# A change to a kernel

A Trainium2 kernel in raw Bass. Each change is traced through the code before it is run; then its result is given, and at the end why.

## The inputs

From the reference program:

~~~python
D_MODEL = 2048
BATCH = 1
SEQ = 256
DEPTH = 2
N_MIXERS = 4
DEEPNORM_ALPHA = (2.0 * DEPTH) ** 0.25
DEEPNORM_BETA = (8.0 * DEPTH) ** -0.25
LN_EPS = 1e-5
D_FF = 4 * D_MODEL
NEG_INF = -1e30
LRU_WIDTH = D_MODEL
LRU_BLOCKS = 8
LRU_BLOCK_W = LRU_WIDTH // LRU_BLOCKS
CONV_WIDTH = 4
LRU_C = 8.0
ATTN_HEAD_DIM = 128
ATTN_HEADS = D_MODEL // ATTN_HEAD_DIM
MOBA_BLOCK = 256
MOBA_TOPK = 3
MOBA_Q_CHUNK = 16
ROPE_THETA = 500000.0
ROPE_DIM = ATTN_HEAD_DIM // 4
RWKV_HEAD_DIM = 64
RWKV_HEADS = D_MODEL // RWKV_HEAD_DIM
RWKV_DECAY_LORA = 96
RWKV_AAA_LORA = 96
RWKV_GATE_LORA = 256
RWKV_LNX_EPS = 64e-5
POOL_WINDOWS = (2, 4, 8, 16)
POOL_GROUPS = len(POOL_WINDOWS)
POOL_GROUP_W = D_MODEL // POOL_GROUPS
kernel_name = "hybrid_rglru_moba_rwkv7_pool_deepnorm"
~~~

The reference program's inputs, by name, type and shape:

~~~text
x: float32 [1, 256, 2048]
ln_g: float32 [2, 2, 2048]
ln_b: float32 [2, 2, 2048]
mlp_w1: float32 [2, 2048, 8192]
mlp_w2: float32 [2, 8192, 2048]
rg_w_in: float32 [1, 2048, 4096]
rg_conv_w: float32 [1, 4, 2048]
rg_conv_b: float32 [1, 2048]
rg_gate_a_w: float32 [1, 8, 256, 256]
rg_gate_a_b: float32 [1, 8, 256]
rg_gate_x_w: float32 [1, 8, 256, 256]
rg_gate_x_b: float32 [1, 8, 256]
rg_lambda: float32 [1, 2048]
rg_w_out: float32 [1, 2048, 2048]
moba_w_qkv: float32 [1, 2048, 6144]
moba_w_out: float32 [1, 2048, 2048]
rwkv_mu: float32 [0, 6, 2048]
rwkv_w_rkv: float32 [0, 3, 2048, 2048]
rwkv_w0: float32 [0, 2048]
rwkv_w_w1: float32 [0, 2048, 96]
rwkv_w_w2: float32 [0, 96, 2048]
rwkv_a0: float32 [0, 2048]
rwkv_a_w1: float32 [0, 2048, 96]
rwkv_a_w2: float32 [0, 96, 2048]
rwkv_g_w1: float32 [0, 2048, 256]
rwkv_g_w2: float32 [0, 256, 2048]
rwkv_k_k: float32 [0, 2048]
rwkv_k_a: float32 [0, 2048]
rwkv_r_k: float32 [0, 32, 64]
rwkv_lnx_g: float32 [0, 2048]
rwkv_lnx_b: float32 [0, 2048]
rwkv_w_out: float32 [0, 2048, 2048]
pool_w: float32 [0, 4, 512, 512]
pool_scale: float32 [0, 2048]
~~~

## The kernel

This version passes the check below. Parts that the changes do not touch are left out, as marked.

~~~python
from contextlib import ExitStack
import numpy as np
import concourse.bass as bass
from concourse import mybir
F32 = mybir.dt.float32
F32R = mybir.dt.float32r
ALU = mybir.AluOpType
ACT = mybir.ActivationFunctionType
AX_X = mybir.AxisListType.X
P = 128
T = 256
D = 2048
NC = D // P
HALVES = T // P
GROUP = 4
NG = NC // GROUP
COLS = GROUP * P
KCH = 2
BLOCKS = NC // KCH
BLK = KCH * COLS
STAGE = 4
SPLITS = 8
AHEAD = 7
D_FF = 8192
SLABS = D_FF // D
# ... lines 26 to 33 left out
QK_SCALE = 128 ** -0.5
# ... lines 35 to 37 left out
B_G = B_GATES + BLOCKS
B_RO = B_G + NG * BLOCKS
B_MLP0 = B_RO + NG * BLOCKS
B_QKV = B_MLP0 + 2 * SLABS * NG * BLOCKS
B_MO = B_QKV + 3 * NG * BLOCKS
B_MLP1 = B_MO + NG * BLOCKS
B_END = B_MLP1 + 2 * SLABS * NG * BLOCKS
SLAB_BLOCKS = 2 * NG * BLOCKS
T_U, T_G, T_RO, T_MLP0, T_MO, T_MLP1 = 0, 4, 8, 12, 44, 48
R_X, R_CONV, R_RO, R_LN0, R_SQ0, R_LN1, R_ATT, R_LN2, R_SQ1 = 0, 8, 16, 24, 32, 64, 72, 80, 88
LATE = AHEAD + BLOCKS - 1
START = AHEAD + 2
NEXT = LATE + 3
STEPS = 2 * NG
# ... lines 52 to 57 stand in the diff
def build_trunk(nc, x, ln_g, ln_b, mlp_w1, mlp_w2, rg_w_in, rg_conv_w, rg_conv_b, rg_gate_a_w,
                rg_gate_a_b, rg_gate_x_w, rg_gate_x_b, rg_lambda, rg_w_out, moba_w_qkv, moba_w_out,
                rope, out):
    with ExitStack() as ctx:
        def sb(name, shape, dt=F32):
            return ctx.enter_context(nc.sbuf_tensor(name, shape, dt))
        def sem(name):
            return ctx.enter_context(nc.semaphore(name))
        xin = sb("xin", [P, NC, 2, T], F32R)
        hid = sb("hid", [P, NC, 2, T], F32R)
        gate = sb("gate", [P, NC * T])
        f1 = sb("f1", [P, NC * T])
        f2 = sb("f2", [P, NC * T])
        f3 = sb("f3", [P, NC * T])
        wst = sb("wst", [P, STAGE, BLK])
        wh = sb("wh", [P, SPLITS, BLK], F32R)
        wl = sb("wl", [P, SPLITS, BLK], F32R)
        prm = sb("prm", [P, 256])
        ident = sb("ident", [P, P])
        eps = sb("eps", [P, 1])
        ones = sb("ones", [P, P])
        maskt = sb("maskt", [P, 3 * P])
# ... lines 80 to 83 left out
        tok = sb("tok", [P, 3, HALVES])
        stat = sb("stat", [P, 4, 8])
        ps = ctx.enter_context(nc.psum_tensor("ps", [P, 8, 512], F32))
# ... lines 87 to 90 left out
        qg = f3[:, 0:1024].rearrange("p (c t) -> p c t", t=T)
        kg = f3[:, 1024:2048].rearrange("p (c t) -> p c t", t=T)
        vg = f3[:, 2048:3072].rearrange("p (a n) -> p a n", a=HALVES)
        rot = f3[:, 3072:4096].rearrange("p (c t) -> p c t", t=T)
        sqr = f2[:, 0:1024].rearrange("p (q n) -> p q n", q=GROUP)
# ... lines 96 to 102 stand in the diff
        diag = f2[:, 0:4 * P].rearrange("p (h k n) -> p h k n", h=HALVES, k=2)
        norm_t = f3[:, :].rearrange("p (c t) -> p c t", t=T)
        std, rstd, shift = tok[:, 0, :], tok[:, 1, :], tok[:, 2, :]
# ... lines 106 to 112 left out
        wl_done = sem("wl_done")
        mm_done = sem("mm_done")
        pair_ready = sem("pair_ready")
        psum_free = sem("psum_free")
# ... lines 117 to 126 left out
        hl_copied = sem("hl_copied")
# ... lines 128 to 142 left out
        prepped = sem("prepped")
# ... lines 144 to 153 left out
        ln_inv = sem("ln_inv")
        z_dve = sem("z_dve")
        z_pool = sem("z_pool")
# ... lines 157 to 162 stand in the diff
        att_link = sem("att_link")
        bias_ready = sem("bias_ready")
# ... lines 165 to 172 stand in the diff
        out_link = sem("out_link")
        q_ready = sem("q_ready")
        out_shift = sem("out_shift")
        diag_ready = sem("diag_ready")
        out_sum = sem("out_sum")
        out_act = sem("out_act")
        out_done = sem("out_done")
# ... lines 180 to 185 stand in the diff
            return ps[:, 4 + k % 4, :].rearrange("p (c t) -> p c t", t=T)
        def cols_of(w, first):
            return w.rearrange("(b k p) n -> b p k n", k=KCH, p=P)[:, :, :, bass.ds(first, COLS)]
        block = ctx.enter_context(nc.Block())
        @block.sync
        def _(sp):
            def load_block(src, kb, b):
                slot = kb % STAGE
                if b is not None:
                    sp.wait_ge(wl_done, b - (STAGE - 1))
                sp.dma_start(wst[:, slot, :].rearrange("p (k n) -> p k n", k=KCH), src)\
                  .then_inc(stage_full[slot], 16)
            def load_turn(w, col, b, also={}):
                col = sp.snap(col)
                src = cols_of(w, col)
                for kb in range(BLOCKS):
                    if kb in also:
                        also[kb]()
                    load_block(src[kb], kb, b + kb)
# ... lines 205 to 247 left out
            def load_mlp(layer, b0, sq0, free):
# ... lines 249 to 262 left out
                def load_w2_pair(s, b, also):
                    slab = sp.snap(s + 0)
                    for n, (t, kb) in enumerate(W2_ORDER):
                        if n in also:
                            also[n]()
                        src = w2[bass.ds(slab, 1), kb * KCH * P:(kb + 1) * KCH * P, t * COLS:(t + 1) * COLS]
                        load_block(src.rearrange("s (k p) n -> p (s k) n", p=P), n, b + n)
                with sp.Fori(0, SLABS) as s:
# ... lines 271 to 274 left out
                    for t in range(2, NG):
                        load_turn(mlp_w1[layer], s * D + t * COLS, b0 + s * SLAB_BLOCKS + t * BLOCKS, squares(t - 2))
                    bw = b0 + NG * BLOCKS + s * SLAB_BLOCKS
                    load_w2_pair(s, bw, {**squares(2), **{BLOCKS + n: f for n, f in squares(3).items()}})
                    with sp.Fori(2, NG) as t:
# ... lines 280 to 291 stand in the diff
                for g in range(1, NG):
                    sp.wait_ge(out_done, h * (NG - 1) + g)
                    cols = slice(g * COLS, (g + 1) * COLS)
                    sp.dma_start(out[0, h * P:(h + 1) * P, cols], res[:, h, cols]).then_inc(stored, 16)
            sp.wait_ge(stored, 16 * HALVES * NG)
        @block.gpsimd
        def _(pool):
            pool.memset(ident[:, :], 0.0).then_inc(consts, 1)
            pool.memset(ones[:, :], 1.0 / D).then_inc(consts, 1)
            pool.memset(maskt[:, :], 0.0).then_inc(consts, 1)
# ... lines 302 to 315 left out
        def _(pe):
            one_by_one = [(n, low) for n in range(GROUP) for low in range(2)]
            by_twos = [(n, low) for m in range(0, GROUP, 2) for low in range(2) for n in (m, m + 1)]
            def turn(src, half, b, ready, between={}, halved=False):
                dst = banks(half)
                for kb in range(BLOCKS):
                    if kb in between:
                        between[kb]()
                    pe.wait_ge(pair_ready, ready + (kb + 1))
                    if halved and kb == 0:
                        pe.wait_ge(first_lo, 1)
                    else:
                        pe.wait_ge(wl_done, b + kb + 1)
                    for c in range(kb * KCH, (kb + 1) * KCH):
                        if halved and c == 1:
                            pe.wait_ge(wl_done, 1)
                        s = c // KCH % SPLITS
                        for n, low in (by_twos if kb == 0 else one_by_one):
                            w = slice(c % KCH * COLS + n * P, c % KCH * COLS + (n + 1) * P)
                            if low:
                                mm = pe.matmul(dst[:, n, 0:T], wl[:, s, w], src[:, c, 0, :],
                                               start=False, stop=(c == NC - 1))
# ... lines 338 to 357 stand in the diff
                    for kb in range(BLOCKS):
                        if a == 0:
                            pe.wait_ge(pair_ready, ready + (kb + 1))
# ... lines 361 to 367 stand in the diff
                                norm_unit(n, 0, kb - 3)
                    if a == 0:
                        mm.then_inc(ln_half, 1)
            def pair(src, b, ready, free):
                for j in range(2):
                    pe.wait_ge(psum_free, free + (j - 1))
                    turn(src, j, b + j * BLOCKS, ready)
            def input_pair(k):
                pe.wait_ge(x_loaded[k], 16)
                if k >= 4:
                    pe.wait_ge(pair_ready, R_X + k - 3)
# ... lines 379 to 403 left out
            for gt in range(4):
# ... lines 405 to 409 left out
                for half in range(2):
# ... lines 411 to 414 left out
                    for nl in range(2):
                        n = (gt // 2) * 4 + half * 2 + nl
                        for vc in range(2):
                            o = half * 4 + nl * 2 + vc
                            o_ap = dst[:, o // 2, (o % 2) * T:(o % 2 + 1) * T]
                            for kk in range(2):
# ... lines 421 to 424 left out
                                mm = pe.matmul(o_ap, wl[:, s, w], hid[:, c, 0, :], start=False,
                                               stop=(kk == 1))
                    mm.then_inc(mm_done, 1)
            pe.wait_ge(sig_done, 3)
            with pe.Fori(0, NG // 2) as h:
                for j in range(2):
                    if j == 1:
                        pe.wait_ge(sig_done, 4)
                    pe.wait_ge(psum_free, h * 2 + (T_G + j - 1))
                    turn(xin, j, B_G + h * (2 * BLOCKS) + j * BLOCKS, R_X)
# ... lines 435 to 441 stand in the diff
                    if g < 2:
                        pe.wait_ge(z_dve, Z_DVE * n + g + 1)
# ... lines 444 to 450 left out
                        pe.wait_ge(v_done, STEPS * n + g + 1)
                for q in range(GROUP):
# ... lines 453 to 496 stand in the diff
                        pe.wait_ge(h0_ready, NG * n + kb // 2 + 1)
                    pe.wait_ge(pair_ready, ready + (kb + 1))
                    pe.wait_ge(wl_done, b + kb + 1)
                    for c in range(kb * KCH, (kb + 1) * KCH):
                        for part, low in ((0, 0), (1, 0), (0, 1)):
                            for a in range(HALVES):
# ... lines 503 to 508 stand in the diff
                pe.wait_ge(q_ready, 1)
                for h in range(HALVES):
                    pe.matmul(ps[:, h, :], ident[:, :], bias_row[:, 0:COLS], start=True, stop=False)
# ... lines 512 to 516 left out
            def last_pair(b, ready, free, n):
                pe.wait_ge(psum_free, free - 1)
                token_turn(hid, 0, b, ready)
                pe.wait_ge(psum_free, free)
                last_token_turn(b + BLOCKS, ready, n)
                if n == 3:
# ... lines 523 to 548 stand in the diff
                               ready_h + s * (2 * NG), free + NG + s * (2 * NG) + 2)
                def w1(s):
                    with pe.Fori(0, NG // 2) as h:
# ... lines 552 to 558 left out
                out = b0 + NG * BLOCKS + s * SLAB_BLOCKS
                free_out = free + NG + s * 2 * NG
                w2_pair(s)
# ... lines 562 to 614 stand in the diff
        def _(act):
            def split_hi(b, turn_no, off):
                slot = off % STAGE
                act.wait_ge(stage_full[slot], turn_no * (16 * BLOCKS // STAGE) + 16 * (off // STAGE + 1))
                if not (isinstance(b, int) and b + off < SPLITS):
                    act.wait_ge(mm_done, b + (off - (SPLITS - 1)))
                act.activation(wh[:, off % SPLITS, :], wst[:, slot, :], ACT.Copy).then_inc(wh_done, 1)
            def splits(b, turn_no, lo=AHEAD, hi=AHEAD + BLOCKS):
                for off in range(lo, hi):
                    split_hi(b, turn_no, off)
            def take_hl(half, b, dst, done):
                act.wait_ge(mm_done, b + BLOCKS)
                act.activation(dst, banks(half)[:, :, T:2 * T], ACT.Copy).then_inc(done, 1)
            first = cols_of(rg_w_in[0], D)
# ... lines 629 to 732 left out
            def last_pair(b, no, n):
# ... lines 734 to 750 left out
                if n == 3:
                    output_half(1)
                    for h in range(HALVES):
                        act.wait_ge(out_sum, h + 1)
                        act.activation(res[:, h, 0:COLS], ps[:, h, :], ACT.Copy).then_inc(out_act, 1)
                        act.wait_ge(out_act, h + 1)
                        act.dma_start(out[0, h * P:(h + 1) * P, 0:COLS], res[:, h, 0:COLS]).then_inc(stored, 16)
                    return
                norm_value(n, 0, 3)
                for g in range(NG):
                    norm_value(n, 1, g)
# ... lines 762 to 770 stand in the diff
                    act.wait_ge(sq_turned, sq + s * NG + t + 1)
                    act.activation(hid[:, t * GROUP:(t + 1) * GROUP, 0, :], sq_t, ACT.Copy).then_inc(sq_hi, 1)
                def w1_turns(s):
                    for t in range(NG):
                        b, no = b0 + s * SLAB_BLOCKS + t * BLOCKS, b0 // BLOCKS + s * (2 * NG) + t
# ... lines 776 to 779 left out
                        act.wait_ge(mm_done, b + BLOCKS)
                        if t:
                            act.wait_ge(sq_turned, sq + s * NG + t)
                        for a in range(HALVES):
                            by_part = sqr.rearrange("p q (c a r) -> p a c q r", c=GROUP, a=HALVES)[:, a]
# ... lines 785 to 798 left out
                if n == 3:
                    act.wait_ge(prepped, NG * (n + 1))
                    for dst, src in ((gain_row, ln_g), (bias_row, ln_b)):
                        act.dma_start(dst, src[1, 1:2, :].to_broadcast([P, D])).then_inc(rows_loaded, 16)
                w1_turns(s)
                w2_turns(s, 2)
                out = b0 + NG * BLOCKS + s * SLAB_BLOCKS + 2 * BLOCKS
# ... lines 806 to 840 stand in the diff
        def _(dve):
            def split_lo(b, off):
                dve.wait_ge(wh_done, b + (off + 1))
                if not (isinstance(b, int) and b + off < SPLITS):
                    dve.wait_ge(mm_done, b + (off - (SPLITS - 1)))
                dve.tensor_tensor(wl[:, off % SPLITS, :], wst[:, off % STAGE, :], wh[:, off % SPLITS, :],
                                  ALU.subtract).then_inc(wl_done, 1)
            def splits(b, lo=AHEAD, hi=AHEAD + BLOCKS):
                for off in range(lo, hi):
                    split_lo(b, off)
            def add_hh(half, dst, copied, n):
                dve.wait_ge(copied, n)
                return dve.tensor_tensor(dst, dst, banks(half)[:, :, 0:T], ALU.add)
# ... lines 854 to 982 left out
            def cols_for(g):
                return slice(g * COLS, (g + 1) * COLS)
            def prepare(n, g):
                if n < 0:
                    dve.wait_ge(x_again[g], 16)
                    dve.tensor_scalar(res[:, :, cols_for(g)], res[:, :, cols_for(g)], ALPHA, None, ALU.mult)\
                       .then_inc(prepped, 1)
                else:
                    dve.wait_ge(rows_loaded, 32 * (n + 1))
                    dve.wait_ge(xt_done, STEPS * (n + 2))
                    dve.scalar_tensor_tensor(
                        out=res[:, :, cols_for(g)], in0=res[:, :, cols_for(g)], scalar=ALPHA,
                        in1=gain_row[:, cols_for(g)].unsqueeze(1).to_broadcast([P, HALVES, COLS]),
                        op0=ALU.mult, op1=ALU.mult).then_inc(res_link, 1)
                    dve.wait_ge(res_link, NG * n + g + 1)
                    dve.scalar_tensor_tensor(
                        out=res[:, :, cols_for(g)],
                        in0=bias_row[:, cols_for(g)].unsqueeze(1).to_broadcast([P, HALVES, COLS]), scalar=ALPHA,
                        in1=res[:, :, cols_for(g)], op0=ALU.mult, op1=ALU.add).then_inc(prepped, 1)
            def add_turn(half, b, cols):
                dve.wait_ge(mm_done, b + BLOCKS)
                dve.tensor_tensor(res[:, :, cols], res[:, :, cols], banks(half)[:, 0:HALVES, :], ALU.add)\
                   .then_inc(psum_free, 1)
            def statistics(g, free):
                dve.wait_ge(psum_free, free)
                for h in range(HALVES):
                    dve.bn_stats(bnst[:, h, g, :], res[:, h, cols_for(g)]).then_inc(ln_stat, 1)
            def last_turn(b, free, n):
# ... lines 1011 to 1083 left out
                splits(b, BLOCKS + 4, BLOCKS + 5)
                split_norm(1, 2)
                splits(b, BLOCKS + 5, BLOCKS + 6)
# ... lines 1087 to 1095 stand in the diff
                        last_turn(b, free + t, n)
                        return
                    splits(b, START, LATE)
                    dve.wait_ge(prepped, NG * n + t + 1)
# ... lines 1100 to 1102 left out
            def mlp(b0, sq, free, n):
# ... lines 1104 to 1155 left out
                for t in range(NG):
# ... lines 1157 to 1168 left out
                    if n == 3 and t == 0:
                        dve.wait_ge(rows_loaded, 32 * 4)
                        dve.wait_ge(ln_stat, 8 * n + HALVES)
                        dve.tensor_tensor(res[:, :, cols_for(0)], res[:, :, cols_for(0)],
                                          gain_row[:, cols_for(0)].unsqueeze(1).to_broadcast([P, HALVES, COLS]),
                                          ALU.mult).then_inc(q_ready, 1)
            out_unit(B_RO, T_RO, 0)
            mlp(B_MLP0, 0, T_MLP0, 1)
            cos_t = ropet[:, 0:1, :].to_broadcast([32, GROUP, T])
# ... lines 1178 to 1233 stand in the diff
        "rg_gate_a_b", "rg_gate_x_w", "rg_gate_x_b", "rg_lambda", "rg_w_out", "moba_w_qkv", "moba_w_out"]
def rope_table():
    inv = np.float32(500000.0) ** (-np.arange(0, 32, 2, dtype=np.float32) / np.float32(32))
# ... lines 1237 to 1255 left out
~~~

## The check

Each version is built for the chip and then run in the instruction-level simulator with its race detector on. The run must end, and the outputs must be finite and agree with the reference within bounds. A version can fail by a data race, a semaphore race, a deadlock, NaN or inf, wrong values, a read of memory that it has not written, or a refusal by the build. The simulator fills memory that was never written with NaN and refuses most reads of bytes that still belong to an earlier tile. The race detector takes semaphore waits and drains, with what follows from them, as order. Queue order serves between TensorE's matmuls and transposes, except in the row-tile case below; on another engine it does not order a compute instruction's write after an earlier compute instruction's read, whatever the distance. It also counts as data races, when nothing orders them, two engines on one PSUM bank and 32-partition quadrant, reads included; two matmuls from different row tiles of one tiling mode into one bank and quadrant; and two Pool instructions in which different Q7 cores both read or both write the same 16 partitions, the cores being counted from each operand's start partition. A wait on an engine's compute instruction covers its earlier compute instructions. Most reads of SBUF or PSUM bytes last written under another tensor's name are refused, padding included.

## Change 1, to the kernel above

~~~diff
--- before.py
+++ after.py
@@ -52,6 +52,8 @@
 BEGUN = 6
 Z_DVE = NG + 2
 HELD = BLOCKS - KCH
+MOVES = 16 * GROUP * GROUP
+PV_AT = BLOCKS
 W2_ORDER = [(t, kb) for lo, hi in ((0, HELD), (HELD, BLOCKS)) for t in range(2) for kb in range(lo, hi)]
 W2_DONE = [W2_ORDER.index((t, BLOCKS - 1)) + 1 for t in range(2)]
 C_LNG, C_LNB, C_CONVW, C_CONVB, C_BA, C_BX, C_LAM = 0, 64, 128, 192, 208, 224, 240
@@ -96,7 +98,11 @@
         quad = f2[:, 1024:2048].rearrange("p (i n) -> p i n", i=GROUP)
         sq_t = f2[:, 2048:3072].rearrange("p (c t) -> p c t", t=T)
         cosd = f2[:, 3072:4096].rearrange("p (c t) -> p c t", t=T)
+        qk_out = f2[:, 0:1024].rearrange("p (q n) -> p q n", q=GROUP)
+        qk_quad = f3[:, 3072:4096].rearrange("p (i n) -> p i n", i=GROUP)
         prob = f2[:, 0:1536].rearrange("p (h n) -> p h n", n=3 * P)
+        prob_out = f2[:, 1536:3072].rearrange("p (q n) -> p q n", q=GROUP)
+        prob_quad = f2[:, 0:1536].rearrange("p (i n) -> p i n", i=GROUP)
         probt = f2[:, 1536:3072].rearrange("p (h n) -> p h n", n=3 * P)
         res = f1[:, :].rearrange("p (a n) -> p a n", a=HALVES)
         gain_row, bias_row = gate[:, 0:D], gate[:, D:2 * D]
@@ -157,6 +163,8 @@
         v_done = sem("v_done")
         x_hi = sem("x_hi")
         h0_ready = sem("h0_ready")
+        qk_evict = sem("qk_evict")
+        qk_moved = sem("qk_moved")
         qk_link = sem("qk_link")
         qk_ready = sem("qk_ready")
         scores_done = sem("scores_done")
@@ -165,8 +173,8 @@
         exp_done = sem("exp_done")
         p_ready = sem("p_ready")
         v_stored = sem("v_stored")
-        pt_done = sem("pt_done")
-        pt_copied = sem("pt_copied")
+        p_moved = sem("p_moved")
+        pt_ready = sem("pt_ready")
         pv_done = sem("pv_done")
         pv_hi = sem("pv_hi")
         rows_loaded = sem("rows_loaded")
@@ -180,6 +188,9 @@
         stored = sem("stored")
         by_quad = nc.dram_tensor("sq_by_quad", (P, HALVES * COLS), F32, kind="Internal").ap()
         to_quad = by_quad.rearrange("(q t) (i n) -> i t q n", q=GROUP, i=GROUP)
+        def part_moves(dst, src, of):
+            return [(dst[q * 32:(q + 1) * 32, i, :], src[i * 32:(i + 1) * 32, q, :])
+                    for i in of for q in range(GROUP)]
         def banks(half):
             return ps[:, 4 * half:4 * half + 4, :]
         def xt_bank(k):
@@ -280,12 +291,29 @@
                         load_w2(s, t, bw + t * BLOCKS)
             load_rows(0)
             load_mlp(0, B_MLP0, 0, T_MLP0)
-            with sp.Fori(0, NG) as g:
-                for part in range(3):
-                    load_turn(moba_w_qkv[0], part * D + g * COLS,
-                              B_QKV + (3 * g + part) * BLOCKS)
+            def move_qk(g, part):
+                sp.wait_ge(qk_evict, HALVES * (2 * g + part + 1))
+                if 2 * g + part:
+                    sp.wait_ge(qk_ready, 2 * g + part)
+                for dst, src in part_moves(qk_quad, qk_out, (0, 1)):
+                    sp.dma_start(dst, src).then_inc(qk_moved, 16)
+            def move_p(g):
+                sp.wait_ge(p_ready, g + 1)
+                for dst, src in part_moves(prob_quad, prob_out, (0, 1)):
+                    sp.dma_start(dst, src).then_inc(p_moved, 16)
+            for g in range(NG):
+                k_before = {2: lambda: move_qk(g - 1, 1)} if g else {}
+                p_before = {BLOCKS - 1: lambda: move_p(g - 1)} if g else {}
+                for part, also in enumerate((k_before, p_before, {2: lambda: move_qk(g, 0)})):
+                    load_turn(moba_w_qkv[0], part * D + g * COLS, B_QKV + (3 * g + part) * BLOCKS, also)
             load_rows(1)
-            with sp.Fori(0, NG) as t:
+            for n, (t, kb) in enumerate(W2_ORDER):
+                if n == 2:
+                    move_qk(NG - 1, 1)
+                if n == 2 * BLOCKS - 1:
+                    move_p(NG - 1)
+                load_block(cols_of(moba_w_out[0], t * COLS)[kb], n, B_MO + n)
+            with sp.Fori(2, NG) as t:
                 load_turn(moba_w_out[0], t * COLS, B_MO + t * BLOCKS)
             load_mlp(1, B_MLP1, SLABS * NG, T_MLP1)
             for h in range(HALVES):
@@ -338,20 +366,23 @@
                             else:
                                 pe.matmul(dst[:, n, :], wh[:, s, w], src[:, c, :, :], start=(c == 0), stop=False)
                     mm.then_inc(mm_done, 1)
-            def token_step(src, half, a, c, part, low, at=None):
+            def token_step(src, first, a, c, part, low, at=None):
                 s = (c // KCH if at is None else at) % SPLITS
                 w = slice(c % KCH * COLS, (c % KCH + 1) * COLS)
-                return pe.matmul(banks(half)[:, a, :], src[:, c, part, a * P:(a + 1) * P],
+                dst = ps[:, first + a, :]
+                return pe.matmul(dst, src[:, c, part, a * P:(a + 1) * P],
                                  (wl if low else wh)[:, s, w], start=(c == 0 and part + low == 0),
                                  stop=(c == NC - 1 and low == 1))
-            def token_turn(src, half, b, ready):
+            def token_turn(src, first, b, ready, between={}):
                 for kb in range(BLOCKS):
+                    if kb in between:
+                        between[kb]()
                     pe.wait_ge(pair_ready, ready + (kb + 1))
                     pe.wait_ge(wl_done, b + kb + 1)
                     for c in range(kb * KCH, (kb + 1) * KCH):
                         for part, low in ((0, 0), (1, 0), (0, 1)):
                             for a in range(HALVES):
-                                mm = token_step(src, half, a, c, part, low)
+                                mm = token_step(src, first, a, c, part, low)
                     mm.then_inc(mm_done, 1)
             def last_token_turn(b, ready, n):
                 for a in range(HALVES):
@@ -361,7 +392,7 @@
                             pe.wait_ge(wl_done, b + kb + 1)
                         for c in range(kb * KCH, (kb + 1) * KCH):
                             for part, low in ((0, 0), (1, 0), (0, 1)):
-                                mm = token_step(hid, 1, a, c, part, low)
+                                mm = token_step(hid, 4, a, c, part, low)
                         if a == 1:
                             mm.then_inc(mm_done, 1)
                             if n < 3 and 3 <= kb < 3 + NG:
@@ -435,7 +466,7 @@
             def token_pair(src, b, ready, free):
                 for j in range(2):
                     pe.wait_ge(psum_free, free + (j - 1))
-                    token_turn(src, j, b + j * BLOCKS, ready)
+                    token_turn(src, 4 * j, b + j * BLOCKS, ready)
             def norm_unit(n, h, g):
                 if h == 0:
                     bank = 6 + g % 2
@@ -453,44 +484,17 @@
                     c = g * GROUP + q
                     mm = pe.transpose(ps[:, bank, q * P:(q + 1) * P], res[:, h, c * P:(c + 1) * P], ident[:, :])
                 mm.then_inc(xt_done, 1)
-            def half_of(bank_row, h):
-                return bank_row.rearrange("p (k t) -> p k t", k=2)[:, :, h * P:(h + 1) * P]
             def begin_with_first_half(n, b, free):
                 pe.wait_ge(psum_free, free - 1)
                 for kb in range(BEGUN):
                     pe.wait_ge(h0_ready, NG * n + kb // 2 + 1)
                     pe.wait_ge(wh_done, b + kb + 1)
                     for c in range(kb * KCH, (kb + 1) * KCH):
-                        if n == 1:
-                            for m in range(GROUP):
-                                w = slice(c % KCH * COLS + m * P, c % KCH * COLS + (m + 1) * P)
-                                pe.matmul(half_of(ps[:, m, :], 0), wh[:, c // KCH % SPLITS, w], xin[:, c, :, 0:P],
-                                          start=(c == 0), stop=False)
-                        else:
-                            for part in range(2):
-                                token_step(xin, 0, 0, c, part, 0)
+                        for part in range(2):
+                            token_step(xin, 0, 0, c, part, 0)
                     if kb >= 3:
                         norm_unit(n, 1, kb - 3)
                 norm_unit(n, 1, 3)
-            def begun_turn(n, b, ready):
-                for kb in range(BLOCKS):
-                    if kb >= BEGUN:
-                        pe.wait_ge(h0_ready, NG * n + kb // 2 + 1)
-                    pe.wait_ge(pair_ready, ready + (kb + 1))
-                    pe.wait_ge(wl_done, b + kb + 1)
-                    for c in range(kb * KCH, (kb + 1) * KCH):
-                        s = c // KCH % SPLITS
-                        for m, low in (by_twos if kb == BEGUN else one_by_one):
-                            w = slice(c % KCH * COLS + m * P, c % KCH * COLS + (m + 1) * P)
-                            if low:
-                                mm = pe.matmul(ps[:, m, 0:T], wl[:, s, w], xin[:, c, 0, :],
-                                               start=False, stop=(c == NC - 1))
-                            elif kb < BEGUN:
-                                pe.matmul(half_of(ps[:, m, :], 1), wh[:, s, w], xin[:, c, :, P:T],
-                                          start=False, stop=False)
-                            else:
-                                pe.matmul(ps[:, m, :], wh[:, s, w], xin[:, c, :, :], start=False, stop=False)
-                    mm.then_inc(mm_done, 1)
             def begun_token_turn(n, b, ready):
                 for kb in range(BLOCKS):
                     if kb >= BEGUN:
@@ -503,6 +507,24 @@
                                 if a or low or kb >= BEGUN:
                                     mm = token_step(xin, 0, a, c, part, low)
                     mm.then_inc(mm_done, 1)
+            def scores(g):
+                S = banks(1)
+                pe.wait_ge(qk_ready, 2 * g + 2)
+                if g:
+                    pe.wait_ge(pair_ready, R_ATT + 2 * g)
+                for h in range(GROUP):
+                    pe.matmul(S[:, h, 0:P], qg[:, h, 0:P], kg[:, h, 0:P], start=True, stop=True)
+                    mm = pe.matmul(S[:, h, P:3 * P], qg[:, h, P:T], kg[:, h, :], start=True, stop=True)
+                mm.then_inc(scores_done, 1)
+            def weighted(g):
+                pe.wait_ge(pt_ready, g + 1)
+                pe.wait_ge(v_stored, g + 1)
+                for h in range(GROUP):
+                    o_ap = ps[:, 6 + h // 2, (h % 2) * T:(h % 2 + 1) * T]
+                    pe.matmul(o_ap, vg[:, 0, h * P:(h + 1) * P], probt[:, h, 0:2 * P], start=True, stop=False)
+                    mm = pe.matmul(o_ap[:, P:T], vg[:, 1, h * P:(h + 1) * P], probt[:, h, 2 * P:3 * P],
+                                   start=False, stop=True)
+                mm.then_inc(pv_done, 1)
             def output_sums(free):
                 pe.wait_ge(psum_free, free + 1)
                 pe.wait_ge(rows_loaded, 32 * 4)
@@ -523,26 +545,33 @@
                     output_sums(free)
                     return
                 begin_with_first_half(n, b + 2 * BLOCKS, free + 2)
+            def held_pair(src, b, ready, free, between={}):
+                for n, (t, kb) in enumerate(W2_ORDER):
+                    if n in between:
+                        between[n]()
+                    if kb == 0:
+                        pe.wait_ge(psum_free, free + t - 1)
+                    pe.wait_ge(pair_ready, ready + (kb + 1))
+                    pe.wait_ge(wl_done, b + n + 1)
+                    for c in range(kb * KCH, (kb + 1) * KCH):
+                        for part, low in ((0, 0), (1, 0), (0, 1)):
+                            for a in range(HALVES):
+                                mm = token_step(src, 4 * t, a, c, part, low, n)
+                    mm.then_inc(mm_done, 1)
             def out_unit(b, ready, free, n):
-                token_pair(hid, b, ready, free)
+                if n == 2:
+                    held_pair(hid, b, ready, free, {PV_AT: lambda: weighted(NG - 1)})
+                else:
+                    token_pair(hid, b, ready, free)
                 last_pair(b + 2 * BLOCKS, ready, free + 2, n)
             def mlp(b0, ready_x, ready_h, free, n):
                 begun_token_turn(n - 1, b0, ready_x)
                 pe.wait_ge(psum_free, free)
-                token_turn(xin, 1, b0 + BLOCKS, ready_x)
+                token_turn(xin, 4, b0 + BLOCKS, ready_x)
                 token_pair(xin, b0 + 2 * BLOCKS, ready_x, free + 2)
                 def w2_pair(s):
-                    b = b0 + NG * BLOCKS + s * SLAB_BLOCKS
-                    for n, (t, kb) in enumerate(W2_ORDER):
-                        if kb == 0:
-                            pe.wait_ge(psum_free, free + NG + s * (2 * NG) + t - 1)
-                        pe.wait_ge(pair_ready, ready_h + s * (2 * NG) + (kb + 1))
-                        pe.wait_ge(wl_done, b + n + 1)
-                        for c in range(kb * KCH, (kb + 1) * KCH):
-                            for part, low in ((0, 0), (1, 0), (0, 1)):
-                                for a in range(HALVES):
-                                    mm = token_step(hid, t, a, c, part, low, n)
-                        mm.then_inc(mm_done, 1)
+                    held_pair(hid, b0 + NG * BLOCKS + s * SLAB_BLOCKS, ready_h + s * (2 * NG),
+                              free + NG + s * (2 * NG))
                 def w2(s):
                     w2_pair(s)
                     token_pair(hid, b0 + NG * BLOCKS + s * SLAB_BLOCKS + 2 * BLOCKS,
@@ -562,53 +591,18 @@
                 last_pair(out + 2 * BLOCKS, ready_h + s * (2 * NG), free_out + 2, n)
             out_unit(B_RO, R_RO, T_RO, 0)
             mlp(B_MLP0, R_LN0, R_SQ0, T_MLP0, 1)
-            for it in range(NG // 2):
-                for j in range(2):
-                    g = it * 2 + j
-                    X, Y = banks(j), banks(1 - j)
-                    b = B_QKV + it * (6 * BLOCKS) + j * (3 * BLOCKS)
-                    if g == 0:
-                        begun_turn(1, b, R_LN1)
-                    else:
-                        turn(xin, j, b, R_LN1)
-                    pe.wait_ge(pair_ready, it * 4 + (2 * j + R_ATT))
-                    turn(xin, 1 - j, b + BLOCKS, R_LN1)
-                    pe.wait_ge(qk_ready, it * 4 + 2 * j + 1)
-                    for kb in range(BLOCKS):
-                        if kb == BLOCKS // 2:
-                            pe.wait_ge(qk_ready, it * 4 + 2 * j + 2)
-                            for h in range(GROUP):
-                                pe.matmul(Y[:, h, 0:P], qg[:, h, 0:P], kg[:, h, 0:P], start=True, stop=True)
-                                mm = pe.matmul(Y[:, h, P:3 * P], qg[:, h, P:T], kg[:, h, :],
-                                               start=True, stop=True)
-                            mm.then_inc(scores_done, 1)
-                        pe.wait_ge(wl_done, b + 2 * BLOCKS + kb + 1)
-                        s = kb % SPLITS
-                        for kk in range(KCH):
-                            c = kb * KCH + kk
-                            w = slice(kk * COLS, (kk + 1) * COLS)
-                            for a in range(HALVES):
-                                tok = slice(a * P, (a + 1) * P)
-                                pe.matmul(X[:, a, :], xin[:, c, 0, tok], wh[:, s, w], start=(c == 0), stop=False)
-                                pe.matmul(X[:, a, :], xin[:, c, 1, tok], wh[:, s, w], start=False, stop=False)
-                                mm = pe.matmul(X[:, a, :], xin[:, c, 0, tok], wl[:, s, w], start=False,
-                                               stop=(c == NC - 1))
-                        mm.then_inc(mm_done, 1)
-                    pe.wait_ge(p_ready, g + 1)
-                    for h in range(GROUP):
-                        for k in range(3):
-                            mm = pe.transpose(Y[:, h, k * P:(k + 1) * P], prob[:, h, k * P:(k + 1) * P],
-                                              ident[:, :])
-                        mm.then_inc(pt_done, 1)
-                    pe.wait_ge(v_stored, g + 1)
-                    for h in range(GROUP):
-                        pe.wait_ge(pt_copied, it * (2 * GROUP) + j * GROUP + h + 1)
-                        o_ap = X[:, 2 + h // 2, (h % 2) * T:(h % 2 + 1) * T]
-                        pe.matmul(o_ap, vg[:, 0, h * P:(h + 1) * P], probt[:, h, 0:2 * P],
-                                  start=True, stop=False)
-                        mm = pe.matmul(o_ap[:, P:T], vg[:, 1, h * P:(h + 1) * P], probt[:, h, 2 * P:3 * P],
-                                       start=False, stop=True)
-                    mm.then_inc(pv_done, 1)
+            for g in range(NG):
+                b = B_QKV + 3 * g * BLOCKS
+                own, other = 2 * (g % 2), 2 * (1 - g % 2)
+                if g == 0:
+                    begun_token_turn(1, b, R_LN1)
+                else:
+                    pe.wait_ge(qk_evict, HALVES * 2 * g)
+                    token_turn(xin, own, b, R_LN1)
+                    pe.wait_ge(v_stored, g)
+                token_turn(xin, other, b + BLOCKS, R_LN1, {1: lambda: weighted(g - 1)} if g else {})
+                pe.wait_ge(qk_evict, HALVES * (2 * g + 1))
+                token_turn(xin, own, b + 2 * BLOCKS, R_LN1, {BLOCKS - 1: lambda: scores(g)})
             out_unit(B_MO, R_ATT, T_MO, 2)
             mlp(B_MLP1, R_LN2, R_SQ1, T_MLP1, 3)
         @block.scalar
@@ -762,9 +756,18 @@
                     if g >= 1:
                         splits(b, no, BLOCKS + 5 + g, BLOCKS + 6 + g)
             def out_unit(b0, n):
-                act.activation(tok[:, 1, 0:1], eps[:, 0:1], ACT.Sqrt)
-                for j in range(2):
-                    splits(b0 + j * BLOCKS, b0 // BLOCKS + j, START, NEXT)
+                if n == 0:
+                    act.activation(tok[:, 1, 0:1], eps[:, 0:1], ACT.Sqrt)
+                    splits(b0, b0 // BLOCKS, START, NEXT)
+                else:
+                    exponentials(NG - 1)
+                    splits(b0, b0 // BLOCKS, START, START + 2)
+                    move_p(NG - 1)
+                    splits(b0, b0 // BLOCKS, START + 2, LATE + 2)
+                    weighted_hi(NG - 1)
+                    act.activation(tok[:, 1, 0:1], eps[:, 0:1], ACT.Sqrt)
+                    splits(b0, b0 // BLOCKS, LATE + 2, NEXT)
+                splits(b0 + BLOCKS, b0 // BLOCKS + 1, START, NEXT)
                 last_pair(b0 + 2 * BLOCKS, b0 // BLOCKS + 2, n)
             def mlp(b0, sq, n):
                 def squares_hi(s, t):
@@ -806,35 +809,59 @@
                 last_pair(out, out // BLOCKS, n)
             out_unit(B_RO, 0)
             mlp(B_MLP0, 0, 1)
-            with act.Fori(0, NG // 2) as it:
-                for j in range(2):
-                    g = it * 2 + j
-                    b = B_QKV + it * (6 * BLOCKS) + j * (3 * BLOCKS)
-                    no = B_QKV // BLOCKS + it * 6 + j * 3
-                    for part, dst in enumerate((qg, kg)):
-                        splits(b + part * BLOCKS, no + part, START, LATE)
-                        take_hl((j, 1 - j)[part], b + part * BLOCKS, dst, hl_copied)
-                        splits(b + part * BLOCKS, no + part, LATE, NEXT)
-                    bv, nv = b + 2 * BLOCKS, no + 2
-                    splits(bv, nv, START, AHEAD + 4)
-                    act.wait_ge(bias_ready, g + 1)
-                    for h in range(GROUP):
-                        for a, cols in enumerate((slice(0, P), slice(P, 3 * P))):
-                            ex = act.activation(prob[:, h, cols], prob[:, h, cols], ACT.Exp, scale=QK_SCALE,
-                                                bias=stat[:, h, 2 + a:3 + a], accum_out=stat[:, h, 4 + a:5 + a])
-                    ex.then_inc(exp_done, 1)
-                    splits(bv, nv, AHEAD + 4, LATE)
-                    act.wait_ge(mm_done, bv + BLOCKS)
-                    act.activation(vg, banks(j)[:, 0:2, :], ACT.Copy).then_inc(v_stored, 1)
-                    for h in range(GROUP):
-                        act.wait_ge(pt_done, it * (2 * GROUP) + j * GROUP + h + 1)
-                        act.activation(probt[:, h, :], banks(1 - j)[:, h, 0:3 * P], ACT.Copy)\
-                           .then_inc(pt_copied, 1)
-                    act.wait_ge(pv_done, g + 1)
-                    act.activation(hid[:, bass.ds(g * GROUP, GROUP), 0, :],
-                                   banks(j)[:, 2:4, :].rearrange("p b (c t) -> p (b c) t", t=T),
-                                   ACT.Copy).then_inc(pv_hi, 1)
-                    splits(bv, nv, LATE, NEXT)
+            def take_qk(g, part, first):
+                act.wait_ge(mm_done, B_QKV + (3 * g + part + 1) * BLOCKS)
+                if part == 0 and g:
+                    act.wait_ge(pt_ready, g)
+                if part:
+                    act.wait_ge(qk_moved, MOVES * (2 * g + 1))
+                for a in range(HALVES):
+                    by_part = qk_out.rearrange("p q (c a r) -> p a c q r", c=GROUP, a=HALVES)[:, a]
+                    by_col = ps[:, first + a, :].rearrange("p (c q r) -> p c q r", c=GROUP, q=GROUP)
+                    act.activation(by_part, by_col, ACT.Copy).then_inc(qk_evict, 1)
+                act.wait_ge(qk_evict, HALVES * (2 * g + part + 1))
+                if 2 * g + part:
+                    act.wait_ge(qk_ready, 2 * g + part)
+                for dst, src in part_moves(qk_quad, qk_out, (2, 3)):
+                    act.dma_start(dst, src).then_inc(qk_moved, 16)
+            def exponentials(g):
+                act.wait_ge(bias_ready, g + 1)
+                for h in range(GROUP):
+                    for a, cols in enumerate((slice(0, P), slice(P, 3 * P))):
+                        ex = act.activation(prob[:, h, cols], prob[:, h, cols], ACT.Exp, scale=QK_SCALE,
+                                            bias=stat[:, h, 2 + a:3 + a], accum_out=stat[:, h, 4 + a:5 + a])
+                ex.then_inc(exp_done, 1)
+            def move_p(g):
+                act.wait_ge(p_ready, g + 1)
+                for dst, src in part_moves(prob_quad, prob_out, (2, 3)):
+                    act.dma_start(dst, src).then_inc(p_moved, 16)
+            def weighted_hi(g):
+                act.wait_ge(pv_done, g + 1)
+                act.activation(hid[:, g * GROUP:(g + 1) * GROUP, 0, :],
+                               ps[:, 6:8, :].rearrange("p b (c t) -> p (b c) t", t=T), ACT.Copy).then_inc(pv_hi, 1)
+            for g in range(NG):
+                b, no = B_QKV + 3 * g * BLOCKS, B_QKV // BLOCKS + 3 * g
+                own, other = 2 * (g % 2), 2 * (1 - g % 2)
+                if g:
+                    exponentials(g - 1)
+                splits(b, no, START, START + 2)
+                if g:
+                    move_p(g - 1)
+                splits(b, no, START + 2, LATE + 1)
+                take_qk(g, 0, own)
+                splits(b, no, LATE + 1, NEXT)
+                b, no = b + BLOCKS, no + 1
+                splits(b, no, START, START + 1)
+                if g:
+                    weighted_hi(g - 1)
+                splits(b, no, START + 1, LATE + 1)
+                take_qk(g, 1, other)
+                splits(b, no, LATE + 1, NEXT)
+                b, no = b + BLOCKS, no + 1
+                splits(b, no, START, LATE + 1)
+                act.wait_ge(mm_done, b + BLOCKS)
+                act.activation(vg, ps[:, own:own + 2, :], ACT.Copy).then_inc(v_stored, 1)
+                splits(b, no, LATE + 1, NEXT)
             out_unit(B_MO, 2)
             mlp(B_MLP1, SLABS * NG, 3)
         @block.vector
@@ -1087,9 +1114,52 @@
                 split_norm(0, 3)
                 split_norm(1, 3)
                 splits(b, BLOCKS + 6, BLOCKS + 9)
+            def softmax_end(g):
+                dve.wait_ge(exp_done, g + 1)
+                dve.reciprocal(stat[:, :, 6:8], stat[:, :, 4:6]).then_inc(att_link, 1)
+                dve.wait_ge(att_link, 3 * g + 3)
+                by_part = prob_out.rearrange("p q (h k r) -> p k h q r", k=3, r=32)
+                for k in range(3):
+                    a = min(k, 1)
+                    ins = dve.tensor_tensor(by_part[:, k],
+                                            prob[:, :, k * P:(k + 1) * P].rearrange("p h (q r) -> p h q r", r=32),
+                                            stat[:, :, 6 + a:7 + a].unsqueeze(2).to_broadcast([P, GROUP, GROUP, 32]),
+                                            ALU.mult)
+                ins.then_inc(p_ready, 1)
+            def turn_p(g):
+                dve.wait_ge(p_moved, MOVES * (g + 1))
+                dve.transpose(f2[:, 1536:3072].rearrange("p (b i t) -> p i b t", i=GROUP, t=32),
+                              prob_quad.rearrange("p i (b r) -> p i b r", r=32)).then_inc(pt_ready, 1)
+            def weighted_lo(g):
+                rows = slice(g * GROUP, (g + 1) * GROUP)
+                dve.wait_ge(pv_hi, g + 1)
+                dve.tensor_tensor(hid[:, rows, 1, :], ps[:, 6:8, :].rearrange("p b (c t) -> p (b c) t", t=T),
+                                  hid[:, rows, 0, :], ALU.subtract).then_inc(pair_ready, 2)
             def out_unit(b0, free, n):
+                held = (W2_DONE[0] - BLOCKS) if n == 2 else 0
                 for t in range(NG):
                     b = b0 + t * BLOCKS
+                    if n == 2 and t == 0:
+                        splits(b, START, START + 2)
+                        softmax_end(NG - 1)
+                        prepare(n - 1, t)
+                        splits(b, START + 2, LATE)
+                        turn_p(NG - 1)
+                        splits(b, LATE, LATE + 2)
+                        weighted_lo(NG - 1)
+                        splits(b, LATE + 2, LATE + held)
+                        dve.wait_ge(prepped, NG * n + t + 1)
+                        add_turn(0, b + held, cols_for(t))
+                        statistics(t, free + t + 1)
+                        continue
+                    if n == 2 and t == 1:
+                        prepare(n - 1, t)
+                        splits(b, LATE + held - BLOCKS, LATE)
+                        dve.wait_ge(prepped, NG * n + t + 1)
+                        add_turn(1, b, cols_for(t))
+                        splits(b, LATE, NEXT)
+                        statistics(t, free + t + 1)
+                        continue
                     prepare(n - 1, t)
                     if t == NG - 1:
                         dve.wait_ge(prepped, NG * n + t + 1)
@@ -1178,56 +1248,55 @@
             sin_t = ropet[:, 1:2, :].to_broadcast([32, GROUP, T])
             swap = [k ^ ROPE_HALF for k in range(32)]
             dve.wait_ge(consts, 6)
-            with dve.Fori(0, NG // 2) as it:
-                for j in range(2):
-                    g = it * 2 + j
-                    b = B_QKV + it * (6 * BLOCKS) + j * (3 * BLOCKS)
-                    for part, dst in enumerate((qg, kg)):
-                        splits(b + part * BLOCKS, START, LATE)
-                        links = it * 12 + 6 * j + 3 * part
-                        n = it * 4 + 2 * j + part
-                        add_hh((j, 1 - j)[part], dst, hl_copied, T_RO + n + 1).then_inc(qk_link, 1)
-                        dve.wait_ge(qk_link, links + 1)
-                        dve.tensor_tensor(cosd[0:32, :, :], dst[0:32, :, :], cos_t, ALU.mult)
-                        dve.stream_shuffle(rot[0:32, :, :], dst[0:32, :, :], swap).then_inc(qk_link, 1)
-                        dve.wait_ge(qk_link, links + 2)
-                        dve.tensor_tensor(rot[0:32, :, :], rot[0:32, :, :], sin_t, ALU.mult)\
-                           .then_inc(qk_link, 1)
-                        dve.wait_ge(qk_link, links + 3)
-                        splits(b + part * BLOCKS, LATE, LATE + 1)
-                        dve.tensor_tensor(dst[0:32, :, :], cosd[0:32, :, :], rot[0:32, :, :], ALU.add)\
-                           .then_inc(qk_ready, 1)
-                        splits(b + part * BLOCKS, LATE + 1, NEXT)
-                    bv = b + 2 * BLOCKS
-                    al = it * 6 + 3 * j
-                    splits(bv, START, AHEAD + 3)
-                    dve.wait_ge(scores_done, g + 1)
-                    dve.tensor_tensor(prob, banks(1 - j)[:, :, 0:3 * P],
-                                      maskt[:, :].unsqueeze(1).to_broadcast([P, GROUP, 3 * P]), ALU.add)\
-                       .then_inc(att_link, 1)
-                    dve.wait_ge(att_link, al + 1)
-                    dve.tensor_reduce(stat[:, :, 0:1], prob[:, :, 0:P], AX_X, ALU.max)
-                    dve.tensor_reduce(stat[:, :, 1:2], prob[:, :, P:3 * P], AX_X, ALU.max)\
-                       .then_inc(att_link, 1)
-                    dve.wait_ge(att_link, al + 2)
-                    dve.tensor_scalar(stat[:, :, 2:4], stat[:, :, 0:2], -QK_SCALE, None, ALU.mult)\
-                       .then_inc(bias_ready, 1)
-                    splits(bv, AHEAD + 3, AHEAD + 4)
-                    dve.wait_ge(exp_done, g + 1)
-                    dve.reciprocal(stat[:, :, 6:8], stat[:, :, 4:6]).then_inc(att_link, 1)
-                    dve.wait_ge(att_link, al + 3)
-                    dve.tensor_tensor(prob[:, :, 0:P], prob[:, :, 0:P],
-                                      stat[:, :, 6:7].to_broadcast([P, GROUP, P]), ALU.mult)
-                    dve.tensor_tensor(prob[:, :, P:3 * P], prob[:, :, P:3 * P],
-                                      stat[:, :, 7:8].to_broadcast([P, GROUP, 2 * P]), ALU.mult)\
-                       .then_inc(p_ready, 1)
-                    splits(bv, AHEAD + 4, LATE)
-                    dve.wait_ge(pv_hi, g + 1)
-                    rows = bass.ds(g * GROUP, GROUP)
-                    dve.tensor_tensor(hid[:, rows, 1, :],
-                                      banks(j)[:, 2:4, :].rearrange("p b (c t) -> p (b c) t", t=T),
-                                      hid[:, rows, 0, :], ALU.subtract).then_inc(pair_ready, 2)
-                    splits(bv, LATE, NEXT)
+            def rotate(g, part, dst):
+                links = 3 * (2 * g + part)
+                dve.wait_ge(qk_moved, MOVES * (2 * g + part + 1))
+                dve.transpose(dst.rearrange("p c (a i t) -> p i (c a) t", a=HALVES, t=32),
+                              qk_quad.rearrange("p i (b r) -> p i b r", r=32)).then_inc(qk_link, 1)
+                dve.wait_ge(qk_link, links + 1)
+                dve.tensor_tensor(cosd[0:32, :, :], dst[0:32, :, :], cos_t, ALU.mult)
+                dve.stream_shuffle(rot[0:32, :, :], dst[0:32, :, :], swap).then_inc(qk_link, 1)
+                dve.wait_ge(qk_link, links + 2)
+                dve.tensor_tensor(rot[0:32, :, :], rot[0:32, :, :], sin_t, ALU.mult).then_inc(qk_link, 1)
+            def rotated(g, part, dst):
+                dve.wait_ge(qk_link, 3 * (2 * g + part) + 3)
+                dve.tensor_tensor(dst[0:32, :, :], cosd[0:32, :, :], rot[0:32, :, :], ALU.add).then_inc(qk_ready, 1)
+            for g in range(NG):
+                b = B_QKV + 3 * g * BLOCKS
+                if g:
+                    splits(b, START, START + 2)
+                    softmax_end(g - 1)
+                    splits(b, START + 2, LATE)
+                    turn_p(g - 1)
+                    splits(b, LATE, NEXT)
+                else:
+                    splits(b, START, NEXT)
+                b += BLOCKS
+                splits(b, START, START + 2)
+                if g:
+                    weighted_lo(g - 1)
+                rotate(g, 0, qg)
+                splits(b, START + 2, START + 3)
+                rotated(g, 0, qg)
+                splits(b, START + 3, NEXT)
+                b += BLOCKS
+                splits(b, START, START + 2)
+                rotate(g, 1, kg)
+                splits(b, START + 2, START + 3)
+                rotated(g, 1, kg)
+                splits(b, START + 3, LATE + 1)
+                dve.wait_ge(scores_done, g + 1)
+                dve.tensor_tensor(prob, banks(1)[:, :, 0:3 * P],
+                                  maskt[:, :].unsqueeze(1).to_broadcast([P, GROUP, 3 * P]), ALU.add)\
+                   .then_inc(att_link, 1)
+                dve.wait_ge(att_link, 3 * g + 1)
+                dve.tensor_reduce(stat[:, :, 0:1], prob[:, :, 0:P], AX_X, ALU.max)
+                dve.tensor_reduce(stat[:, :, 1:2], prob[:, :, P:3 * P], AX_X, ALU.max)\
+                   .then_inc(att_link, 1)
+                dve.wait_ge(att_link, 3 * g + 2)
+                dve.tensor_scalar(stat[:, :, 2:4], stat[:, :, 0:2], -QK_SCALE, None, ALU.mult)\
+                   .then_inc(bias_ready, 1)
+                splits(b, LATE + 1, NEXT)
             out_unit(B_MO, T_MO, 2)
             mlp(B_MLP1, SLABS * NG, T_MLP1, 3)
 _INS = ["x", "ln_g", "ln_b", "mlp_w1", "mlp_w2", "rg_w_in", "rg_conv_w", "rg_conv_b", "rg_gate_a_w",
~~~

### Trace

1. Hunks, in order.
- Constants: `MOVES` = 256, `PV_AT` = 8.
- Views: `qk_out` f2[0:1024], `qk_quad` f3[3072:4096] (over `rot`), `prob_quad` f2[0:1536] (over `prob`), `prob_out` f2[1536:3072] (over `probt`).
- Semaphores `qk_evict`, `qk_moved`, `p_moved`, `pt_ready` come in; `pt_done`, `pt_copied` go.
- SP: partition moves between loads; the first two output turns are loaded in W2_ORDER.
- PE: `token_step` takes a bank number. Q, K and V become token turns in banks 0-3, scores use banks 4-7, and weighted values use banks 6-7. `held_pair` serves `out_unit` n=2.
- ACT: `take_qk`, `exponentials`, `move_p`, `weighted_hi`.
- DVE: `softmax_end`, `turn_p`, `weighted_lo`, `rotate`, `rotated`, and a held form of `out_unit`.

2. Constants. BLOCKS=8, HELD=6, START=9, LATE=14, NEXT=17. W2_ORDER is t0 kb0-5 (n=0-5), t1 kb0-5 (n=6-11), t0 kb6-7 (n=12,13), t1 kb6-7 (n=14,15). W2_DONE[0]=14, so `held`=6, and `add_turn(0, b + held, ...)` waits for `mm_done` B_MO+14, when t0 is complete. Consistent.

3. Layout. `take_qk` puts column (c,q,r) of token half a into `qk_out[:, q, (c a r)]`. A move sends rows i*32.. of q to rows q*32.. of i. The 32x32 block transpose then gives partition q*32+r and column (c, a, i, t), which is channel by token. The probabilities follow the same pattern with (h,k). The Trainium skill page on the Vector engine says its transpose works in 32x32 blocks, which is what this needs.

4. Can `qk_moved` be met by the wrong moves? Move n waits `qk_ready` n; `rotated` n-1 raises that after `rotate` n-1 waited for MOVES*n. Each batch is 16 DMAs of 16, or 256. Batches never mix. `p_moved` likewise: `softmax_end(g)` follows `turn_p(g-1)` on DVE.

5. f2[0:1536]. `take_qk(g,0)` overwrites bytes that `turn_p(g-1)` read; `act.wait_ge(pt_ready, g)` closes it. `take_qk(g,1)` waits for MOVES*(2g+1), so the part 0 moves have read. The score add writes `prob` after `rotate(g,1)` waited for all the moves. Its write after DVE's own earlier read in `turn_p` is ordered through pt_ready, ACT, qk_evict, the moves and qk_moved.

6. f2[1536:3072] and f3. `softmax_end(g)` writes `prob_out` after `weighted_lo(g-1)` waited `pv_hi` g, hence after PE read `probt`. `turn_p` waits for `p_moved`, so the DMAs have read `prob_out`. In `rotate`, the shuffle into `rot` waits `qk_link` after the transpose has read `qk_quad`, and the next moves wait `qk_ready`. `vg` is rewritten after ACT has waited `pv_done`. These close.

7. Does a move inside the load stream starve DVE? At output n=2, SP waits for K(3)'s eviction and `qk_ready` 7. ACT evicts after splits through K+14 = V+6, already loaded, and DVE gives `qk_ready` 7 in the K phase. Before n=15, `move_p(3)` waits `p_ready` 4; load 14 needs `wl_done` B_MO+11, met by offset 10, which precedes `softmax_end(3)`. No cycle appears there. A middle trip, `move_p(g-1)` before load K+7: load K+6 needs `wl_done` K+3, and offset 10 of Q is block K+2, again before `softmax_end`.

8. Banks 0-3. At g=1 own=2: Q writes banks 2,3 after `qk_evict` 4, which is K(0)'s eviction from those banks. K writes banks 0,1 after `v_stored` 1. V returns to 2,3 after `qk_evict` 6. At g=3, K sits in banks 0,1 and V in 2,3. The output's t=0 then writes 0,1; `scores(3)` had waited `qk_ready` 8, so K is out.

9. Banks 4-7 between groups. `weighted(g-1)` overwrites banks 6,7 only after `pt_ready` g, which DVE gives after reading the scores. `scores(g)` waits `pair_ready` R_ATT+2g, given by `weighted_lo(g-1)`. Closed for g=1,2,3.

10. Banks 4,5 at the hand-over to the output product: what orders t=1 after DVE's read of scores(3)? `scores(3)` writes banks 4-7 before V block 7. DVE then does `dve.wait_ge(scores_done, g + 1)` and `dve.tensor_tensor(prob, banks(1)[:, :, 0:3 * P], ...)`. PE goes on with V block 7, n=0-5 in banks 0,1, and at n=6 (t=1, kb=0) `token_step(src, 4 * t, ...)` writes banks 4 and 5. The waits at n=6 are:
- `pe.wait_ge(psum_free, free + t - 1)` = 44. T_MLP0 + 32 turns = 44, so MLP0 already met it; the printed attention code raises `psum_free` nowhere.
- `pair_ready` R_ATT+1 = 73, met by `weighted_lo(0)`. The preceding n=5 needs 78, met by `weighted_lo(2)` in group 3's K phase, before the score add.
- `wl_done` B_MO+7.

11. Which split gives B_MO+7? The V(3) turn has b = B_MO-8. DVE runs offsets 9,10, then `rotate`, then 11, then `rotated`, then `splits(b, START + 3, LATE + 1)` = offsets 12,13,14. Offset 14 is block B_MO+6 and raises `wl_done` to B_MO+7. Only after that come `wait_ge(scores_done, 4)` and the score add. Offset 15, the first split after the add, gives B_MO+8, which PE asks for at n=7. So n=6 lacks the edge by one block.

12. Could another wait in between cover it? V block 7 needs `wl_done` B_MO and the LN1 pairs. n=0-5 need at most `wl_done` B_MO+6. `weighted(3)`, whose `pt_ready` 4 would imply the read, stands at `PV_AT` = 8, after n=6 and n=7. In the removed order, t=1 followed all eight blocks of t=0, the last waiting for `pair_ready` R_ATT+8 = 80 from the last group; taking the held order removed that edge. No ACT signal is waited on at n=6 either. The distance of 84 matmuls makes an actual overlap unlikely, but it is not a semaphore edge. The Trainium skill's PSUM page says to guard PSUM by bank and quadrant with semaphores; here DVE's read and PE's write also share the same columns.

13. Remaining output steps. `weighted(3)` at n=8 uses banks 6,7, disjoint from 4,5, and waits `pt_ready` 4. `weighted_lo(3)` gives R_ATT+8 before n=12 needs R_ATT+7. DVE offsets 14,15 need `mm_done` up to B_MO+8, given by n=7. This completes.

14. Forecast. Addressing, move counts and progress hold in the printed lines. The fault is the n=6 matmul into banks 4 and 5, unordered with DVE's read of the last group's scores. The missing edge is a fact of the program on every schedule, so the race detector should report a data race on PSUM.

Verdict before the run: it fails with a data race (chance of passing: 7 in 100).

### Result

The version failed with a data race.

~~~text
PsumBankConflict: PSUM bank conflict (core 0): PE WRITE(ps) and the earlier DVE READ(ps) both use PSUM bank 4, partitions 0-31, and nothing orders them: the earlier instruction is DVE instruction #809 and engine PE is only synchronized with DVE instructions through #808.
Prior Instruction I-14895 : DVE TensorTensor wait:S[scores_done]>=4 out=[dt.float32@f2_set:[[4096, 128], [1, 1536]]] in=[dt.float32@ps_set+2048:[[4096, 128], [512, 4], [1, 384]], dt.float32@maskt_set:[[384, 128], [0, 4], [1, 384]]] op=AluOpType.add  update:S[att_link]++1
Current Instruction I-7487 :  PE Matmult wait:S[wl_done]>=463 out=[dt.float32@ps_set+2048:[[4096, 128], [1, 512]]] in=[dt.float32r@wh_set+6144:[[8192, 128], [1, 512]], dt.float32r@hid_set:[[8192, 128], [1, 128]]] start_tensor_calc=True stop_tensor_calc=False tile_size=(128, 128) tile_position=(0, 0) 
~~~

## Trying a fix

Steps 10 to 12 found this: DVE #809 is the last score add, and the PE Matmult waiting for `wl_done` 463, B_MO+7, is n=6 writing bank 4. DVE's order reaches only #808. PE needs `bias_ready` 4, which follows that read, before n=6.

~~~diff
--- before.py
+++ after.py
@@ -561,5 +561,6 @@
             def out_unit(b, ready, free, n):
                 if n == 2:
-                    held_pair(hid, b, ready, free, {PV_AT: lambda: weighted(NG - 1)})
+                    held_pair(hid, b, ready, free, {HELD: lambda: pe.wait_ge(bias_ready, NG),
+                                                    PV_AT: lambda: weighted(NG - 1)})
                 else:
                     token_pair(hid, b, ready, free)
~~~

`HELD` is 6, so the wait stands before the first write to banks 4 and 5. The fourth `bias_ready` follows the score add through `att_link`, and no later increment exists. DVE reaches it needing only `scores_done` 4 and splits through B_MO+6, whose slots V blocks free, so no cycle forms. Banks 6 and 7 already have `pt_ready`. The remaining risk is a fault after n=6, especially in left-out normalisation lines. Chance of passing: 88 in 100.

The patched version passed the check.

The run confirms that the added wait orders the score read before banks 4 and 5 are rewritten, and that nothing after it fails in the simulator; the patched version was not run on a chip. It cures the fault, and the held order stays. `bias_ready` also covers the two reductions and the scaling after the read, so n=6 gives up overlap with them, while n=7 already waited for offset 15, which DVE runs after them; `att_link` 10 would name the add itself.

## Why change 1 failed

The PSUM page's rule decides: guard by bank and quadrant with semaphores. Before the change the last scores were in `banks(0)`, and `pe.wait_ge(p_ready, g + 1)` followed DVE's read before PE reused them. That page says that the chip does not arbitrate; offset 14 can release write and read together when weights arrive late, so a collision or overwritten scores are possible (not run).

The trace in hindsight. The forecast was right; steps 10 and 11 decided it. Step 12 is right that the held order removed the `pair_ready` 80 edge before t=1, since n=5 asks only for 78. It leaves out that the removed code did not rest on that edge for its last scores: `p_ready` covered their read. Its "makes an actual overlap unlikely" is a guess: 84 matmuls is counted correctly, but n=6 waits for the split just before the read. The patched version's pass settles the doubts of steps 5 to 9 and 13 for the simulator.

To carry over. When a change moves a PSUM read to other banks or reorders the matmuls that write them, take the first matmul into each bank and quadrant after the read and check whether the waits before it reach the instruction that reads, not only an earlier one on its engine.
